# A change to a kernel

A Trainium2 kernel in raw Bass. Each change is traced through the code before it is run; then its result is given, and at the end why.

## The inputs

From the reference program:

~~~python
D_MODEL = 1024
BATCH = 1
SEQ = 512
DEPTH = 2
DEC_BATCH = 1
DEC_SEQ = 32
PAST_LEN = 128
CHUNK = 64
Q_BLOCK = 128
HEAD_DIM = 64
ROPE_THETA = 10000.0
NORM_EPS = 1e-6
A_HEADS = 6
IDX_HEADS = 4
IDX_DIM = 64
TOPK_MAX = 256
B_HEADS = 6
FORGET_BIAS_INIT = 3.0
POOL_WINDOWS = (2, 4, 8, 16)
POOL_GROUPS = 4
POOL_GROUP_DIM = 64
POOL_WIDTH = POOL_GROUPS * POOL_GROUP_DIM
POOL_HIST = max(POOL_WINDOWS) - 1
D_FF = 2816
N_EXPERTS = 8
TOP_K_EXPERTS = 2
D_FF_EXPERT = 1408
N_DENSE = (DEPTH + 1) // 2
N_MOE = DEPTH // 2
IN_SIZES = (A_HEADS * HEAD_DIM, HEAD_DIM, HEAD_DIM, IDX_HEADS * IDX_DIM, IDX_HEADS, IDX_DIM,
            B_HEADS * HEAD_DIM, B_HEADS * HEAD_DIM, B_HEADS * HEAD_DIM, B_HEADS, POOL_WIDTH, 3 * D_MODEL)
IN_SPLITS = tuple(int(v) for v in np.cumsum(IN_SIZES)[:-1])
N_IN = int(sum(IN_SIZES))
kernel_name = 'hybrid_streaming_encoder_step'
~~~

The reference program's inputs, by name, type and shape:

~~~text
x_prompt: float32 [1, 512, 1024]
x_sample: float32 [1, 32, 1024]
cache_a_kvi: float32 [2, 1, 128, 3, 64]
cache_b_kv: float32 [2, 1, 128, 2, 6, 64]
cache_b_logf: float32 [2, 1, 128, 6]
state_c_pool: float32 [2, 1, 15, 256]
c_prompt: float32 [1, 1024]
c_sample: float32 [1, 1024]
ada_w: float32 [2, 1024, 6144]
ada_b: float32 [2, 6144]
norm_mix_g: float32 [2, 1024]
w_in: float32 [2, 1024, 5322]
b_forget: float32 [2, 6]
pool_w: float32 [2, 4, 64, 64]
pool_scale: float32 [2, 256]
w_br_a: float32 [2, 384, 1024]
w_br_b: float32 [2, 384, 1024]
w_br_c: float32 [2, 256, 1024]
w_out: float32 [2, 1024, 1024]
norm_ffn_g: float32 [2, 1024]
ffn_w_gate: float32 [1, 1024, 2816]
ffn_w_up: float32 [1, 1024, 2816]
ffn_w_down: float32 [1, 2816, 1024]
moe_router_w: float32 [1, 1024, 8]
moe_router_b: float32 [1, 8]
moe_w_gate: float32 [1, 8, 1024, 1408]
moe_w_up: float32 [1, 8, 1024, 1408]
moe_w_down: float32 [1, 8, 1408, 1024]
final_norm_g: float32 [1024]
~~~

## The kernel

This version passes the check below. Parts that the changes do not touch are left out, as marked.

~~~python
import numpy as np
import concourse.bass as bass
from concourse import mybir
from concourse.alu_op_type import AluOpType as ALU
from contextlib import ExitStack
FP = mybir.dt.float32
BF = mybir.dt.bfloat16
FR = mybir.dt.float32r
ACT = mybir.ActivationFunctionType
AX = mybir.AxisListType
ds = bass.ds
P = 128
D = 1024
KD = D // P
SEQ, DEC, PAST = 512, 32, 128
NTOK = SEQ + DEC
HALF = NTOK // 2
DEPTH = 2
TILES = SEQ // P + 1
SAMPLE = TILES - 1
HD = 64
# ... lines 22 to 25 left out
K_SAMPLE = min(256, (DEC + PAST) // 4)
NEXP = 8
# ... lines 28 to 34 stand in the diff
AQ, AK, AV, IQ = 0, 384, 448, 512
IW, IK = 768, 772
BQ, BK, BV = 836, 1220, 1604
BF_, CU, GL = 1988, 1994, 2250
# ... lines 39 to 44 left out
NSLOT = 4
SLOT = 2048
V_ADAB, V_NMIX, V_NFFN, V_PSC, V_FIN, V_C, V_ROWS = 0, 48, 56, 64, 66, 74, 90
M_SH1, M_SC1, M_G1, M_SH2, M_SC2, M_G2 = 0, 8, 16, 24, 32, 40
KW = [128, 256, 384, 512, PAST + DEC]
ROWS = [P, P, P, P, DEC]
MOFF = [0, 128, 384, 768, 1280]
MTOT = 1440
KEYS = SEQ + PAST + DEC
KCOL = [0, 0, 0, 0, SEQ]
def tok(t):
    return slice(t * P, t * P + ROWS[t])
def keycol(t):
    return slice(t * P, (t + 1) * P) if t < SAMPLE else slice(SEQ + PAST, KEYS)
class Ring:
    def __init__(self):
        self.n = {"begun": 0, "split": 0}
        self.fills, self.last, self.plan = [0] * NSLOT, [None] * NSLOT, {}
    def phase(self, name, iters, dmas, kind="begun"):
        n, per, after, own, before = len(dmas), [0] * NSLOT, [], [], []
        for j, m in enumerate(dmas):
            per[j % NSLOT] += m
            after.append(per[j % NSLOT])
        for j in range(min(NSLOT, n)):
            mine = [i for i in range(n) if i % NSLOT == j][-1]
            own.append(n - mine if iters > 1 else None)
            before.append(self.last[j])
        self.plan[name] = (kind, self.n[kind], list(self.fills), per, after, n, own, before)
        for s in range(NSLOT):
            self.fills[s] += iters * per[s]
        for j in range(n):
            self.last[j % NSLOT] = (kind, self.n[kind] + (iters - 1) * n + j)
        self.n[kind] += iters * n
    def ghost(self):
        self.n["begun"] += 1
    def full(self, name, it, j):
        _, _, fills, per, after, _, _, _ = self.plan[name]
        return (it * per[j % NSLOT] + (fills[j % NSLOT] + after[j])) * 16
    def value(self, kind, index):
        return index + 2 if kind == "begun" else index * 2 + 2
    def free(self, name, it, j):
        kind, first, _, _, _, n, own, before = self.plan[name]
# ... lines 87 to 94 left out
class Chain:
    def __init__(self, eng, sem):
        self.eng, self.sem, self.base, self.k = eng, sem, 0, 0
    def link(self, ins):
        self.k += 1
        ins.then_inc(self.sem, 1)
        self.eng.wait_ge(self.sem, self.base + self.k)
# ... lines 102 to 107 stand in the diff
def encoder_step(nc, t_in, t_out):
    ring = Ring()
    for L in range(DEPTH):
        ring.phase(("ada", L), 6, [1] * 4)
        ring.phase(("z", L), ZITER, [1] * ZBODY)
        ring.phase(("gates", L), 3, [1] * 4)
# ... lines 114 to 120 stand in the diff
        start += -start % 64
        size = nc.sbuf_usable_end - start - 64
        ctx.enter_context(nc.sbuf_tensor("arena", [P, size // 4], FP))
        place = {"next": start}
        def sb(name, shape, dt=FP, over=None):
            n = int(np.prod(shape[1:])) * (2 if dt == BF else 4)
            n += -n % 32
            if over is None:
                at = place["next"]
                place["next"] += n
                assert place["next"] <= start + size, name
            else:
                at, room = place[over]
                assert n <= room, name
            place[name] = (at, n)
            return nc.alloc_sbuf_tensor_at(name, shape, dt, offset=at)
        def sem(name):
            return ctx.enter_context(nc.semaphore(name))
        xT = sb("xT", [P, KD, NTOK])
        hT = sb("hT", [P, KD, NTOK])
        z = sb("z", [P, TILES, ZW])
        gT = sb("gT", [P, 3 * KD, NTOK])
        slots = sb("slots", [P, NSLOT, SLOT])
        oT = sb("oT", [P, KD, NTOK])
        qk = sb("qk", [P, 1760])
        pp = sb("pp", [P, 2, 2, 512])
        amask = sb("amask", [P, MTOT], BF)
        cmask = sb("cmask", [P, P], BF)
        ident = sb("ident", [P, P])
        identb = sb("identb", [P, P], BF)
        ones = sb("ones", [P, P])
        tri = sb("tri", [P, P])
        cs = sb("cs", [P, TILES, 2, 32])
        past = sb("past", [P, 966])
        vecT = sb("vecT", [P, DEPTH, V_ROWS])
# ... lines 156 to 159 left out
        logf = sb("logf", [P, TILES, BH])
        lft = sb("lft", [P, 3, TILES, BH])
# ... lines 162 to 167 stand in the diff
        rsum = sb("rsum", [P, 2, AH])
        rinv = sb("rinv", [P, 2, AH])
# ... lines 170 to 175 stand in the diff
        score = oTf[:, 0:1312]
# ... lines 177 to 194 left out
        zf = z[:, :, :].rearrange("p t n -> p (t n)")
        sqs = [zf[:, 0:KD * NTOK].rearrange("p (k n) -> p k n", k=KD), hT]
# ... lines 197 to 206 stand in the diff
        def halves(ap):
            return ap.rearrange("p (a n) -> p a n", a=2)
        slot_full = [sem(f"slot_full{s}") for s in range(NSLOT)]
        block_begun = sem("block_begun")
# ... lines 211 to 216 stand in the diff
        vrow_loaded = sem("vrow_loaded")
# ... lines 218 to 225 left out
        x_upd = sem("x_upd")
# ... lines 227 to 240 left out
        pt_ready, pt_evac, pv_done = sem("pt_ready"), sem("pt_evac"), sem("pv_done")
# ... lines 242 to 248 stand in the diff
        y_ready, y_evac = sem("y_ready"), sem("y_evac")
        outs_done, y_sent = sem("outs_done"), sem("y_sent")
        act_chain, dve_chain = sem("act_chain"), sem("dve_chain")
        NZ = ZITER * ZBODY * TILES
# ... lines 253 to 261 stand in the diff
                return [(0, PAST, "past"), (PAST, DEC, SAMPLE)]
# ... lines 263 to 270 left out
        def _(sp):
# ... lines 272 to 280 left out
            for L in range(DEPTH):
# ... lines 282 to 303 left out
                with sp.Fori(0, 2) as it:
                    for j in range(2):
                        dst = cols(j, 256)
                        fill(("branch", L), it, j,
                             [(dst[:, a:b, :], w_br[i][:, :, ds(it * 512 + j * 256, 256)])
                              for i, (a, b) in enumerate(((0, 3), (3, 6), (6, 8)))])
# ... lines 310 to 316 stand in the diff
                            gu = slot.rearrange("p (w k n) -> p w k n", w=2, k=KD)
                            if L == 0:
# ... lines 319 to 325 stand in the diff
                            d0 = (j - FB) * P
                            dst = slot[:, 0:FB * P].rearrange("p (f n) -> p f n", f=FB)
# ... lines 328 to 341 stand in the diff
            sp.wait_ge(y_sent, 32)
            sp.wait_ge(outs_done, 160 * DEPTH)
        @block.gpsimd
        def _(pool):
# ... lines 346 to 358 left out
            for L in range(DEPTH):
# ... lines 360 to 368 left out
                for pre, zz, nt in (("p", z[:, 0:SAMPLE, :], SEQ), ("s", z[0:DEC, SAMPLE:TILES, :], DEC)):
# ... lines 370 to 379 left out
                    pool.dma_start(rows("logf_" + pre).rearrange("(t p) h -> p t h", p=p), lf).then_inc(outs_done, 16)
                    last = nt // P - 1 if nt == SEQ else 0
                    pool.dma_start(rows("pool_" + pre), zz[p - HIST:p, last, CU:CU + PW]).then_inc(outs_done, 16)
                pool.wait_ge(is_ready, 16 * (L + 1))
                pool.memset(qk[0:HD, 512:1024], 0.0).then_inc(poolw_zero, 1)
                pool.dma_start(hist, t_in["state_c_pool"][L, 0]).then_inc(poolw_loaded, 16)
# ... lines 386 to 391 stand in the diff
            def landed(name, it, j):
                pe.wait_ge(slot_full[j % NSLOT], ring.full(name, it, j))
# ... lines 394 to 430 left out
            for L in range(DEPTH):
# ... lines 432 to 654 left out
                if L == 1:
                    for t in range(TILES):
                        for k in range(KD):
# ... lines 658 to 678 stand in the diff
                def split_product(out_pair, buf, nk, rhs, first, last_part, each=None):
                    for k in range(nk):
                        if each:
                            each(k)
                        for h in range(2):
                            c = slice(h * HALF, (h + 1) * HALF)
                            for i, (a, b) in enumerate(((0, 0), (0, 1), (1, 0))):
# ... lines 686 to 692 stand in the diff
                        pe.wait_ge(w_split, it * units + (n0 * units + 2 * j + w + 1))
                    for f in range(FB):
                        q = 2 * (f % 2)
                        if f < 2:
                            pe.wait_ge(x_upd, it * KD + (xu(L, "out") - (1 if f == 0 else 0)))
# ... lines 698 to 707 left out
                    for d in range(KD):
                        if d < 2:
                            pe.wait_ge(hid_ready, it * FB + (n0 * FB + FB - 1))
                        elif d >= 4:
                            pe.wait_ge(x_upd, it * KD + (xu(L, "out") + d - 3))
                        def hid_there(k):
                            if d == 0 and k == FB - FLO - 1:
                                pe.wait_ge(hid_ready, it * FB + (n0 * FB + FB))
                        unit_split(FB + d, 0)
# ... lines 717 to 723 stand in the diff
                for g in range(2):
# ... lines 725 to 732 left out
        def _(act):
            ch = Chain(act, act_chain)
            A = nc.scalar.activation
# ... lines 736 to 762 left out
            for L in range(DEPTH):
# ... lines 764 to 828 left out
                     lambda k, s: mod[:, M_SH2 + k, s:s + 1], 0)
# ... lines 830 to 845 stand in the diff
                        if w == 0:
                            act.wait_ge(slot_full[j % NSLOT], ring.full(("ffn", L), it, j))
                        if j:
                            act.wait_ge(unit_done[w], it * nb + (n0 * nb + j))
                        else:
                            act.wait_ge(x_upd, it * KD + xu(L, "out"))
                        n = KD * P if j < FB else (FLO if w == 0 else FB - FLO) * P
                        c0 = w * (KD * P if j < FB else FLO * P)
                        A(wR[:, w, 0, 0:n], slots[:, j % NSLOT, c0:c0 + n], ACT.Copy).then_inc(w_high, 1)
                    def silu(f):
                        act.wait_ge(unit_done[0], it * nb + (n0 * nb + f + 1))
                        if f >= 2:
                            act.wait_ge(hid_ready, it * FB + (n0 * FB + f - 1))
                        A(halves(sg[f % 2]), pair(2 * (f % 2)), ACT.Silu).then_inc(sg_ready, 1)
                    for j in range(FB + KD):
                        high(j, 0)
# ... lines 862 to 868 stand in the diff
                A(xin[0:ROWS[t], t, g * 512:(g + 1) * 512], ps[0:ROWS[t], i % 8, :], ACT.Copy).then_inc(y_evac, 1)
        @block.vector
        def _(dve):
# ... lines 872 to 896 left out
            for L in range(DEPTH):
# ... lines 898 to 1056 left out
                def residual(pr, k, gate):
                    for s, hh, a, b in ((0, 0, 0, HALF), (0, 1, HALF, SEQ), (1, 1, SEQ, NTOK)):
                        x = xT[:, k, a:b]
                        last = V.scalar_tensor_tensor(x, ps[:, 2 * pr + hh, a - hh * HALF:b - hh * HALF],
                                                      mod[:, gate + k, s:s + 1], x, ALU.mult, ALU.add)
                    last.then_inc(x_upd, 1)
                for d in range(KD):
                    dve.wait_ge(r_ready, KD * L + d + 1)
                    residual(d % 4, d, M_G1)
# ... lines 1066 to 1079 stand in the diff
                        ch.link(V.tensor_tensor(lg[0:r, a:b, :],
                                                ps[0:r, 4, a * NEXP:b * NEXP].rearrange("p (t e) -> p t e", e=NEXP),
# ... lines 1082 to 1085 left out
                    first = pre[:, :, 0:1].to_broadcast([P, TILES, NEXP])
# ... lines 1087 to 1092 left out
                    ch.link(last)
                    ch.link(V.tensor_reduce(c2[:, :, 0:1], gt, AX.X, ALU.add))
# ... lines 1095 to 1106 stand in the diff
                    ch.enter(it, 0, 2 * FB)
                    def low(j, w):
                        dve.wait_ge(w_high, it * units + (n0 * units + 2 * j + w + 1))
                        n = KD * P if j < FB else (FLO if w == 0 else FB - FLO) * P
# ... lines 1111 to 1125 stand in the diff
                        V.tensor_tensor(hidR[:, 1, f, :], hidf, hidR[:, 0, f, :].bitcast(FP), ALU.subtract)\
                            .then_inc(hid_ready, 1)
# ... lines 1128 to 1135 stand in the diff
                        d = j - FB - 1
                        if d >= 0:
                            dve.wait_ge(unit_done[1], it * nb + (n0 * nb + FB + d + 1))
                            dve.wait_ge(x_upd, it * KD + (xu(L, "out") + d))
                            residual((d + 2) % 4, d, M_G2)
# ... lines 1141 to 1148 stand in the diff
          "w_out", "norm_ffn_g", "ffn_w_gate", "ffn_w_up", "ffn_w_down", "moe_router_w", "moe_router_b",
# ... lines 1150 to 1155 left out
def constants():
    ident = np.eye(P, dtype=np.float32)
    tri = np.triu(np.ones((P, P), np.float32))
# ... lines 1159 to 1165 left out
    rope = np.stack([np.cos(ang), np.sin(ang)], axis=2).astype(np.float32).reshape(P, TILES * HD)
    pool = np.zeros((P, 4, 512), np.float32)
    s, t = np.arange(P)[:, None], np.arange(P)[None, :]
    for g, w in enumerate((2, 4, 8, 16)):
# ... lines 1170 to 1173 left out
        pool[:, 2, c] = ((t + P - s) < w).astype(np.float32) / w
# ... lines 1175 to 1181 stand in the diff
    nc = bacc.Bacc("TRN2", target_bir_lowering=False, num_devices=1)
    arrays, t_in, t_out = {}, {}, {}
    consts = constants()
    for name in INPUTS + list(consts):
        a = np.ascontiguousarray(consts[name] if name in consts else inputs[name])
        arrays["in_" + name] = a
        t_in[name] = nc.dram_tensor("in_" + name, a.shape, FP, kind="ExternalInput").ap()
    for name, shape in OUTPUTS:
        t_out[name] = nc.dram_tensor("out_" + name, shape, FP, kind="ExternalOutput").ap()
# ... lines 1191 to 1193 left out
~~~

## The check

Each version is built for the chip and then run in the instruction-level simulator with its race detector on. The run must end, and the outputs must be finite and agree with the reference within bounds. A version can fail by a data race, a semaphore race, a deadlock, NaN or inf, wrong values, a read of memory that it has not written, or a refusal by the build. The simulator fills memory that was never written with NaN and refuses most reads of bytes that still belong to an earlier tile. The race detector takes semaphore waits and drains, with what follows from them, as order. Queue order serves between TensorE's matmuls and transposes, except in the row-tile case below; on another engine it does not order a compute instruction's write after an earlier compute instruction's read, whatever the distance. It also counts as data races, when nothing orders them, two engines on one PSUM bank and 32-partition quadrant, reads included; two matmuls from different row tiles of one tiling mode into one bank and quadrant; and two Pool instructions in which different Q7 cores both read or both write the same 16 partitions, the cores being counted from each operand's start partition. A wait on an engine's compute instruction covers its earlier compute instructions. Most reads of SBUF or PSUM bytes last written under another tensor's name are refused, padding included.

## Change 1, to the kernel above

~~~diff
--- before.py
+++ after.py
@@ -28,7 +28,12 @@
 FEXP = 1408
 FLO = 6
 FB = FEXP // P
-EXPERTS = (2, NEXP)
+HALVES = 2
+TOP = 2
+CAP = 176
+CH = CAP // 2
+MAX_PASS = NEXP + TOP * NTOK // CAP + 1
+NWB = 4
 NORM_EPS = 1e-6
 NEG = -1e30
 LOWEST = -3e38
@@ -102,6 +107,8 @@
     def enter(self, it, start, per):
         self.total = self.base + self.k
         self.base, self.k, self.per = (it - start) * per + self.total, 0, per
+    def after_loop(self, iters, per):
+        self.base, self.k = iters * per + self.total, 0
     def leave(self, iters):
         assert self.k == self.per, (self.k, self.per)
         self.base, self.k = self.total + iters * self.per, 0
@@ -114,7 +121,7 @@
         ring.phase(("branch", L), 2, [3] * 2)
         ring.phase(("out", L), 2, [1] * 2)
         ring.ghost()
-        ring.phase(("ffn", L), EXPERTS[L], [2] * FB + [1] * KD, "split")
+        ring.phase(("ffn", L), HALVES, [2] * FB + [1] * KD, "split")
     ctx = ExitStack()
     with ctx:
         start = nc.sbuf_base
@@ -162,6 +169,8 @@
         bfb = sb("bfb", [P, DEPTH, BH])
         rb = sb("rb", [P, NEXP])
         rw = sb("rw", [P, KD, NEXP])
+        iota = sb("iota", [P, CAP + 2], over="amask")
+        etab = sb("etab", [P, MAX_PASS + 1], mybir.dt.int32, over="cmask")
         m8 = sb("m8", [P, 8])
         stat = sb("stat", [P, 4])
         nmax = sb("nmax", [P, 12])
@@ -170,6 +179,22 @@
         hR = sb("hR", [P, 2, KD, NTOK], FR, over="z")
         hidR = sb("hidR", [P, 2, FB, NTOK], FR, over="gT")
         wR = sb("wR", [P, 2, 2, KD * P], FR, over="hT")
+        hTok = sb("hTok", [P, 2, TILES, D], FR, over="z")
+        g_at = {"next": place["gT"][0], "end": sum(place["gT"])}
+        def over_gates(name, shape, dt):
+            place["_piece"] = (g_at["next"], g_at["end"] - g_at["next"])
+            t = sb(name, shape, dt, over="_piece")
+            g_at["next"] = place[name][0] + place[name][1]
+            return t
+        hg = over_gates("hg", [P, KD, 2, CAP], FR)
+        hidE = over_gates("hidE", [P, 2, FB, CAP], FR)
+        w_extra = over_gates("w_extra", [P, 2, KD * P], FR)
+        pick = over_gates("pick", [P, TILES, CAP], FR)
+        pickT = over_gates("pickT", [CH, 2, NTOK], FR)
+        yR = over_gates("yR", [CH, 2, 2, 2, P], FR)
+        yT = over_gates("yT", [P, 2, CAP], FP)
+        w_pp = sb("w_pp", [P, 2, KD * P], FR, over="pp")
+        wE = [wR[:, 0], wR[:, 1], w_extra[:, :, :], w_pp[:, :, :]]
         xin = z[:, :, 0:D]
         vrow = gT[:, 0, 0:2 * P].rearrange("p (l n) -> p l n", l=2)
         oTf = oT[:, :, :].rearrange("p k n -> p (k n)")
@@ -197,10 +222,22 @@
         zq = 2 * KD * NTOK
         sg = [zf[:, zq + i * NTOK:zq + (i + 1) * NTOK] for i in range(2)]
         hidf = zf[:, zq + 2 * NTOK:zq + 3 * NTOK]
-        gateT = zf[0:NEXP, zq + 3 * NTOK:zq + 4 * NTOK]
-        r0 = zq + 4 * NTOK
-        rt = [zf[:, r0 + 40 * i:r0 + 40 * (i + 1)].rearrange("p (t e) -> p t e", t=TILES) for i in range(8)]
-        gbc = oT
+        ze = 2 * TILES * D
+        sge = [zf[:, ze + i * CAP:ze + (i + 1) * CAP] for i in range(2)]
+        hide = zf[:, ze + 2 * CAP:ze + 3 * CAP]
+        gcomp = zf[:, ze + 3 * CAP:ze + 4 * CAP]
+        r0 = ze + 4 * CAP
+        qf = qk[:, :]
+        rt = [qf[:, 40 * i:40 * (i + 1)].rearrange("p (t e) -> p t e", t=TILES) for i in range(8)]
+        rowno = qf[:, 320:360].rearrange("p (t e) -> p t e", t=TILES)
+        tab = qf[:, 360:360 + 8 * 8]
+        t3 = qf[:, 424:424 + MAX_PASS * NEXP].rearrange("p (n e) -> p n e", e=NEXP)
+        q0 = 424 + MAX_PASS * NEXP
+        epass, cpass, spass = (qf[:, q0 + i * MAX_PASS:q0 + (i + 1) * MAX_PASS] for i in range(3))
+        q1 = q0 + 3 * MAX_PASS
+        rcol, gcol, jcol = qf[:, q1:q1 + TILES], qf[:, q1 + 8:q1 + 8 + TILES], qf[:, q1 + 16:q1 + 18]
+        rowT = qf[0:NEXP, q1 + 24:q1 + 24 + NTOK]
+        rbc = oT
         ps = ctx.enter_context(nc.psum_tensor("ps", [P, 8, 512], FP))
         def pair(i):
             return ps[:, 2 * i:2 * i + 2, 0:HALF]
@@ -211,6 +248,13 @@
         w_high, w_split = sem("w_high"), sem("w_split")
         unit_done = [sem("unit_done0"), sem("unit_done1")]
         h_split = sem("h_split")
+        tokpad, ht_ready, htok_high, htok_ready = sem("tokpad"), sem("ht_ready"), sem("htok_high"), sem("htok_ready")
+        sel_ready, cnt_ready, table_ready = sem("sel_ready"), sem("cnt_ready"), sem("table_ready")
+        pick_ready, pickT_ready = sem("pick_ready"), sem("pickT_ready")
+        gath_ready, gath_evac, gc_ready, gc_evac = sem("gath_ready"), sem("gath_evac"), sem("gc_ready"), sem("gc_evac")
+        yt_ready, yc_ready, ytok_ready, y_high, y_split, sc_ready = (sem("yt_ready"), sem("yc_ready"), sem("ytok_ready"),
+                                                                     sem("y_high"), sem("y_split"), sem("sc_ready"))
+        e_gated, iota_loaded = sem("e_gated"), sem("iota_loaded")
         ada_done = sem("ada_done")
         x_loaded = sem("x_loaded")
         consts_loaded = sem("consts_loaded")
@@ -242,7 +286,7 @@
         o_evac, ot_ready, ot_evac = sem("o_evac"), sem("ot_ready"), sem("ot_evac")
         b_ready, b_evac, m_ready = sem("b_ready"), sem("b_evac"), sem("m_ready")
         r_ready = sem("r_ready")
-        sg_ready, sgg_ready, hid_ready = sem("sg_ready"), sem("sgg_ready"), sem("hid_ready")
+        sg_ready, hid_ready = sem("sg_ready"), sem("hid_ready")
         rl_ready, gate_ready, gt_ready, gt_evac, gb_ready, gb_evac = (sem("rl_ready"), sem("gate_ready"), sem("gt_ready"),
                                                                       sem("gt_evac"), sem("gb_ready"), sem("gb_evac"))
         rexp_in, rexp_out = sem("rexp_in"), sem("rexp_out")
@@ -253,9 +297,9 @@
         NATT = TILES * 2 * AH
         NTM = TILES * 2
         def xu(L, stage):
-            base = sum(KD * (1 + EXPERTS[l]) for l in range(L))
-            return base + {"start": 0, "out": KD, "ffn": KD * (1 + EXPERTS[L])}[stage]
-        fexp_base = [0, EXPERTS[0]]
+            base = sum(KD * (1 + HALVES) for l in range(L))
+            return base + {"start": 0, "out": KD, "ffn": KD * (1 + HALVES)}[stage]
+        fexp_base = [0, HALVES]
         items = [(t, m, h) for t in (SAMPLE, 0, 1, 2, 3) for m in range(2) for h in range(AH)]
         def key_blocks(t):
             if t == SAMPLE:
@@ -310,7 +354,7 @@
                 with sp.Fori(0, 2) as it:
                     for j in range(2):
                         fill(("out", L), it, j, [(cols(j, 256), w_out[:, :, ds(it * 512 + j * 256, 256)])])
-                def ffn_fill(it):
+                def ffn_fill(it, e=None):
                     for j in range(FB + KD):
                         slot = slots[:, j % NSLOT, :]
                         if j < FB:
@@ -319,7 +363,7 @@
                                 srcs = [t_in[n][0].rearrange("(k p) n -> p k n", p=P)[:, :, ds(it * FEXP + j * P, P)]
                                         for n in ("ffn_w_gate", "ffn_w_up")]
                             else:
-                                srcs = [t_in[n][0, ds(it, 1)].rearrange("e (k p) n -> p (e k) n", p=P)[:, :, j * P:(j + 1) * P]
+                                srcs = [t_in[n][0, ds(e, 1)].rearrange("e (k p) n -> p (e k) n", p=P)[:, :, j * P:(j + 1) * P]
                                         for n in ("moe_w_gate", "moe_w_up")]
                             fill(("ffn", L), it, j, [(gu[:, w], srcs[w]) for w in range(2)])
                         else:
@@ -328,14 +372,17 @@
                             if L == 0:
                                 src = t_in["ffn_w_down"][0, ds(it * FEXP, FEXP)].rearrange("(f p) n -> p f n", p=P)
                             else:
-                                src = t_in["moe_w_down"][0, ds(it, 1)].rearrange("e (f p) n -> p (e f) n", p=P)
+                                src = t_in["moe_w_down"][0, ds(e, 1)].rearrange("e (f p) n -> p (e f) n", p=P)
                             fill(("ffn", L), it, j, [(dst, src[:, :, d0:d0 + P])])
                 if L == 0:
-                    for it in range(EXPERTS[0]):
+                    for it in range(HALVES):
                         ffn_fill(it)
                 else:
-                    with sp.Fori(0, EXPERTS[L]) as it:
-                        ffn_fill(it)
+                    sp.wait_ge(table_ready, 1)
+                    passes = sp.value_load(etab[0:1, MAX_PASS:MAX_PASS + 1], min_val=NEXP, max_val=MAX_PASS)
+                    with sp.Fori(0, passes) as it:
+                        expert = sp.value_load(etab[0:1, ds(it, 1)], min_val=0, max_val=NEXP - 1)
+                        ffn_fill(it, expert)
             sp.wait_ge(y_evac, 2 * TILES)
             sp.dma_start(t_out["y_prompt"][0].rearrange("(t p) d -> p t d", p=P), xin[:, 0:SAMPLE, :]).then_inc(y_sent, 16)
             sp.dma_start(t_out["y_sample"][0], xin[0:DEC, SAMPLE, :]).then_inc(y_sent, 16)
@@ -386,6 +433,8 @@
                 pool.wait_ge(poolw_zero, L + 1)
                 for g in range(4):
                     pool.dma_start(poolw[:, g, (g % 2) * HD:(g % 2 + 1) * HD], t_in["pool_w"][L, g]).then_inc(poolw_loaded, 16)
+            pool.wait_ge(ot_evac, DEPTH * NTM)
+            pool.dma_start(iota[:, :], t_in["c_iota"]).then_inc(iota_loaded, 16)
         @block.tensor
         def _(pe):
             mm = nc.tensor.matmul
@@ -658,21 +707,115 @@
                             last = mm(ps[0:ROWS[t], 4, t * NEXP:(t + 1) * NEXP], hT[:, k, tok(t)], rw[:, k, :],
                                       start=(k == 0), stop=(k == KD - 1))
                     last.then_inc(rl_ready, 1)
+                    for i in range(2 * TILES):
+                        t, g = i // 2, i % 2
+                        if i >= 4:
+                            pe.wait_ge(htok_ready, i - 3)
+                        for q in range(4):
+                            last = nc.tensor.transpose(ps[0:ROWS[t], i % 4, q * P:(q + 1) * P], hT[:, 4 * g + q, tok(t)],
+                                                       ident[:, :])
+                        last.then_inc(ht_ready, 1)
+                    pe.wait_ge(sel_ready, 1)
+                    for t in range(TILES):
+                        for q in range(t + 1):
+                            mm(ps[:, 5, t * NEXP:(t + 1) * NEXP], (tri if q == t else ones)[:, :], rt[3][:, q, :],
+                               start=(q == 0), stop=(q == t))
+                    for t in range(TILES):
+                        last = mm(ps[:, 5, TILES * NEXP:(TILES + 1) * NEXP], ones[:, :], rt[3][:, t, :],
+                                  start=(t == 0), stop=(t == TILES - 1))
+                    last.then_inc(cnt_ready, 1)
                     pe.wait_ge(gate_ready, 1)
                     for t in range(TILES):
-                        bank, c0 = (5, t * P) if t < SAMPLE else (6, 0)
-                        last = nc.tensor.transpose(ps[0:NEXP, bank, c0:c0 + ROWS[t]], rt[6][0:ROWS[t], t, :],
+                        bank, c0 = (6, t * P) if t < SAMPLE else (7, 0)
+                        last = nc.tensor.transpose(ps[0:NEXP, bank, c0:c0 + ROWS[t]], rowno[0:ROWS[t], t, :],
                                                    ident[0:ROWS[t], 0:ROWS[t]])
                     last.then_inc(gt_ready, 1)
                     pe.wait_ge(gt_evac, 1)
+                    pe.wait_ge(htok_ready, 2 * TILES)
                     for e in range(NEXP):
                         if e >= 2:
                             pe.wait_ge(gb_evac, e - 1)
                         for h in range(2):
                             last = mm(ps[:, 2 * (e % 2) + h, 0:HALF], ident[0:NEXP, e:e + 1].to_broadcast([NEXP, P]),
-                                      gateT[:, h * HALF:(h + 1) * HALF], start=True, stop=True)
+                                      rowT[:, h * HALF:(h + 1) * HALF], start=True, stop=True)
                         last.then_inc(gb_ready, 1)
                     pe.wait_ge(gb_evac, NEXP)
+                    pe.wait_ge(table_ready, 1)
+                    passes = pe.value_load(etab[0:1, MAX_PASS:MAX_PASS + 1], min_val=NEXP, max_val=MAX_PASS)
+                    U = 2 * (FB + KD)
+                    w0, done0 = HALVES * U, HALVES * (FB + KD)
+                    def gather(n):
+                        pe.wait_ge(pick_ready, n + 1)
+                        for k in range(KD):
+                            b = 4 + k % 2
+                            if k >= 2:
+                                pe.wait_ge(gath_evac, n * KD + (k - 1))
+                            for part in range(2):
+                                for t in range(TILES):
+                                    last = mm(ps[:, b, part * CAP:(part + 1) * CAP], hTok[:, part, t, k * P:(k + 1) * P],
+                                              pick[:, t, :], start=(t == 0), stop=(t == TILES - 1))
+                            last.then_inc(gath_ready, 1)
+                        for t in range(TILES):
+                            last = mm(ps[:, 6, 0:CAP], gcol[:, t:t + 1].to_broadcast([P, P]), pick[:, t, :].bitcast(FP),
+                                      start=(t == 0), stop=(t == TILES - 1))
+                        last.then_inc(gc_ready, 1)
+                    gather(0)
+                    with pe.Fori(0, passes) as it:
+                        def unit(bank, j, w, nk, rhs, first, final):
+                            u = 2 * j + w
+                            pe.wait_ge(w_split, it * U + (w0 + u + 1))
+                            for k in range(nk):
+                                for i, (a, b) in enumerate(((0, 0), (0, 1), (1, 0))):
+                                    last = mm(ps[:, bank, 0:CAP], wE[u % NWB][:, a, k * P:(k + 1) * P], rhs(k, b),
+                                              start=(first and k == 0 and i == 0), stop=(final and k == nk - 1 and i == 2))
+                            last.then_inc(unit_done[0], 1)
+                        pe.wait_ge(gath_evac, (it + 1) * KD)
+                        for f in range(FB):
+                            if f >= 2:
+                                pe.wait_ge(sg_ready, it * FB + (2 * FB + f - 1))
+                            elif f == 0:
+                                pe.wait_ge(x_upd, it * KD + xu(L, "out"))
+                            unit(f % 2, f, 0, KD, lambda k, b: hg[:, k, b, :], True, True)
+                            if f >= 2:
+                                pe.wait_ge(hid_ready, it * FB + (2 * FB + f - 1))
+                            unit(2 + f % 2, f, 1, KD, lambda k, b: hg[:, k, b, :], True, True)
+                        gather(it + 1)
+                        pe.wait_ge(hid_ready, it * FB + 3 * FB)
+                        def to_tokens(d):
+                            pe.wait_ge(yc_ready, it * KD + (d + 1))
+                            if d >= 2:
+                                pe.wait_ge(y_split, it * KD + (d - 1))
+                            for c in range(2):
+                                last = nc.tensor.transpose(ps[0:CH, 2 + d % 2, c * P:(c + 1) * P],
+                                                           yT[:, d % 2, c * CH:(c + 1) * CH], ident[:, :])
+                            last.then_inc(ytok_ready, 1)
+                        def scatter(d):
+                            pe.wait_ge(y_split, it * KD + (d + 1))
+                            if d == 0:
+                                pe.wait_ge(pickT_ready, it + 1)
+                                pe.wait_ge(gath_evac, (it + 1) * KD + KD)
+                                pe.wait_ge(gc_evac, it + 2)
+                            if d >= 2:
+                                pe.wait_ge(x_upd, it * KD + (xu(L, "out") + d - 1))
+                            for h in range(2):
+                                i = 0
+                                for c in range(2):
+                                    for part in range(2):
+                                        last = mm(ps[:, 4 + 2 * (d % 2) + h, 0:HALF], yR[:, d % 2, part, c, :],
+                                                  pickT[:, c, h * HALF:(h + 1) * HALF], start=(i == 0), stop=(i == 3))
+                                        i += 1
+                            last.then_inc(sc_ready, 1)
+                        for d in range(KD + 2):
+                            if d < KD:
+                                if d >= 2:
+                                    pe.wait_ge(yc_ready, it * KD + (d - 1))
+                                unit(d % 2, FB + d, 0, FLO, lambda k, b: hidE[:, b, k, :], True, False)
+                                unit(d % 2, FB + d, 1, FB - FLO, lambda k, b: hidE[:, b, FLO + k, :], False, True)
+                            if 1 <= d <= KD:
+                                to_tokens(d - 1)
+                            if d >= 2:
+                                scatter(d - 2)
+                    continue
                 pe.wait_ge(h_split, KD * (L + 1))
                 if L == 0:
                     pe.wait_ge(m_ready, KD)
@@ -686,7 +829,7 @@
                                 last = mm(ps[:, 2 * out_pair + h, 0:HALF], wR[:, buf, a, k * P:(k + 1) * P], rhs(k, b)[:, c],
                                           start=(first and k == 0 and i == 0), stop=(last_part and k == nk - 1 and i == 2))
                     last.then_inc(unit_done[buf], 1)
-                with pe.Fori(0, EXPERTS[L]) as it:
+                with pe.Fori(0, HALVES) as it:
                     n0 = fexp_base[L]
                     units = 2 * (FB + KD)
                     def unit_split(j, w):
@@ -717,7 +860,7 @@
                         split_product((d + 2) % 4, 0, FLO, lambda k, b: hidR[:, b, k, :], True, False)
                         unit_split(FB + d, 1)
                         split_product((d + 2) % 4, 1, FB - FLO, lambda k, b: hidR[:, b, FLO + k, :], False, True, hid_there)
-            pe.wait_ge(x_upd, xu(DEPTH - 1, "ffn"))
+            pe.wait_ge(x_upd, passes * KD + xu(DEPTH - 1, "out"))
             norm_sums(2 * DEPTH)
             pe.wait_ge(h_ready, KD * (2 * DEPTH + 1))
             for t in range(TILES):
@@ -830,16 +973,77 @@
                 if L == 1:
                     act.wait_ge(rexp_in, 1)
                     A(rt[5], rt[5], ACT.Exp).then_inc(rexp_out, 1)
+                    for i in range(2 * TILES):
+                        t, g = i // 2, i % 2
+                        act.wait_ge(ht_ready, i + 1)
+                        if t == SAMPLE:
+                            act.wait_ge(tokpad, 1)
+                        A(hTok[0:ROWS[t], 0, t, g * 512:(g + 1) * 512], ps[0:ROWS[t], i % 4, :], ACT.Copy)\
+                            .then_inc(htok_high, 1)
                     act.wait_ge(gt_ready, 1)
-                    A(gateT[:, 0:SEQ], ps[0:NEXP, 5, :], ACT.Copy)
-                    A(gateT[:, SEQ:NTOK], ps[0:NEXP, 6, 0:DEC], ACT.Copy).then_inc(gt_evac, 1)
+                    A(rowT[:, 0:SEQ], ps[0:NEXP, 6, :], ACT.Copy)
+                    A(rowT[:, SEQ:NTOK], ps[0:NEXP, 7, 0:DEC], ACT.Copy).then_inc(gt_evac, 1)
                     for e in range(NEXP):
                         act.wait_ge(gb_ready, e + 1)
-                        A(halves(gbc[:, e, :]), pair(e % 2), ACT.Copy).then_inc(gb_evac, 1)
-                if L == 1:
-                    act.wait_ge(rl_ready, 1)
+                        A(halves(rbc[:, e, :]), pair(e % 2), ACT.Copy).then_inc(gb_evac, 1)
+                    act.wait_ge(htok_ready, 2 * TILES)
+                    act.wait_ge(table_ready, 1)
+                    passes = act.value_load(etab[0:1, MAX_PASS:MAX_PASS + 1], min_val=NEXP, max_val=MAX_PASS)
+                    U = 2 * (FB + KD)
+                    w0, done0 = HALVES * U, HALVES * (FB + KD)
+                    def gathered(n):
+                        for k in range(KD):
+                            act.wait_ge(gath_ready, n * KD + (k + 1))
+                            A(hg[:, k, :, :], ps[:, 4 + k % 2, 0:2 * CAP].rearrange("p (a n) -> p a n", a=2), ACT.Copy)\
+                                .then_inc(gath_evac, 1)
+                        act.wait_ge(gc_ready, n + 1)
+                        A(gcomp, ps[:, 6, 0:CAP], ACT.Copy).then_inc(gc_evac, 1)
+                    gathered(0)
+                    with act.Fori(0, passes) as it:
+                        def high(j, w):
+                            u = 2 * j + w
+                            if w == 0:
+                                act.wait_ge(slot_full[j % NSLOT], ring.full(("ffn", L), it, j))
+                            before = u - NWB if u >= NWB else max(v for v in range(U) if v % NWB == u) - U
+                            act.wait_ge(unit_done[0], it * U + (done0 + before + 1))
+                            n = KD * P if j < FB else (FLO if w == 0 else FB - FLO) * P
+                            c0 = w * (KD * P if j < FB else FLO * P)
+                            A(wE[u % NWB][:, 0, 0:n], slots[:, j % NSLOT, c0:c0 + n], ACT.Copy).then_inc(w_high, 1)
+                        def silu(f):
+                            act.wait_ge(unit_done[0], it * U + (done0 + 2 * f + 1))
+                            if f >= 2:
+                                act.wait_ge(hid_ready, it * FB + (2 * FB + f - 1))
+                            A(sge[f % 2], ps[:, f % 2, 0:CAP], ACT.Silu).then_inc(sg_ready, 1)
+                        def y_copy(d):
+                            act.wait_ge(unit_done[0], it * U + (done0 + 2 * (FB + d) + 2))
+                            if d >= 2:
+                                act.wait_ge(ytok_ready, it * KD + (d - 1))
+                            A(yT[:, d % 2, :], ps[:, d % 2, 0:CAP], ACT.Copy).then_inc(yc_ready, 1)
+                        def y_high_part(d):
+                            act.wait_ge(ytok_ready, it * KD + (d + 1))
+                            if d >= 2:
+                                act.wait_ge(sc_ready, it * KD + (d - 1))
+                            A(yR[:, d % 2, 0, :, :], ps[0:CH, 2 + d % 2, 0:2 * P].rearrange("p (c n) -> p c n", c=2),
+                              ACT.Copy).then_inc(y_high, 1)
+                        for j in range(FB + KD):
+                            high(j, 0)
+                            if 1 <= j <= FB:
+                                silu(j - 1)
+                            high(j, 1)
+                            if j == FB:
+                                act.wait_ge(e_gated, (it + 1) * FB)
+                                gathered(it + 1)
+                            d = j - FB
+                            if d >= 1:
+                                y_copy(d - 1)
+                            if d >= 2:
+                                y_high_part(d - 2)
+                        y_copy(KD - 1)
+                        y_high_part(KD - 2)
+                        y_high_part(KD - 1)
+                    continue
                 act.wait_ge(h_split, KD * (L + 1))
-                with act.Fori(0, EXPERTS[L]) as it:
+                with act.Fori(0, HALVES) as it:
                     n0 = fexp_base[L]
                     nb = FB + KD
                     def high(j, w):
@@ -862,7 +1066,7 @@
                         if 1 <= j <= FB:
                             silu(j - 1)
                         high(j, 1)
-            norm(2 * DEPTH, xu(DEPTH - 1, "ffn") - KD, lambda k, s: vecT[:, 0, V_FIN + k:V_FIN + k + 1], None, 0)
+            norm(2 * DEPTH, passes * KD + (xu(DEPTH - 1, "out") - KD), lambda k, s: vecT[:, 0, V_FIN + k:V_FIN + k + 1], None, 0)
             for i in range(2 * TILES):
                 t, g = i // 2, i % 2
                 act.wait_ge(y_ready, i + 1)
@@ -1066,14 +1270,15 @@
                 dve.wait_ge(x_upd, xu(L, "out"))
                 stats(2 * L + 1)
                 dve.wait_ge(outs_done, 160 * (L + 1))
-                for k in range(KD):
+                for k in range(KD if L == 0 else 0):
                     dve.wait_ge(h_ready, KD * (2 * L + 1) + k + 1)
                     ch.link(V.tensor_copy(hR[:, 0, k, :], hT[:, k, :]))
                     V.tensor_tensor(hR[:, 1, k, :], hT[:, k, :], hR[:, 0, k, :].bitcast(FP), ALU.subtract)\
                         .then_inc(h_split, 1)
                 if L == 1:
                     lg, eq, gt, rk, pre, ex, ga, c2 = rt
-                    dve.wait_ge(outs_done, 160 * 2)
+                    V.memset(hTok[:, :, SAMPLE, :], 0.0).then_inc(tokpad, 1)
+                    dve.wait_ge(rl_ready, 1)
                     ch.link(V.memset(lg, 0.0))
                     dve.wait_ge(rl_ready, 1)
                     for a, b, r in ((0, SAMPLE, P), (SAMPLE, TILES, DEC)):
@@ -1095,12 +1300,119 @@
                     ch.link(V.tensor_tensor(rk, rk, c2[:, :, 0:1].to_broadcast([P, TILES, NEXP]), ALU.add))
                     ch.link(V.scalar_tensor_tensor(rk, rk, 2.0, eq, ALU.is_le, ALU.mult))
                     ch.link(V.tensor_tensor(rk, rk, gt, ALU.add))
+                    for a, b in ((DEC, 2 * DEC), (2 * DEC, P)):
+                        last = V.memset(rk[a:b, SAMPLE, :], 0.0)
+                    last.then_inc(sel_ready, 1)
+                    dve.wait_ge(sel_ready, 1)
                     dve.wait_ge(rexp_out, 1)
                     ch.link(V.tensor_tensor(ex, ex, rk, ALU.mult))
                     ch.link(V.tensor_reduce(c2[:, :, 0:1], ex, AX.X, ALU.add))
                     ch.link(V.reciprocal(c2[:, :, 1:2], c2[:, :, 0:1]))
-                    V.tensor_tensor(ga, ex, c2[:, :, 1:2].to_broadcast([P, TILES, NEXP]), ALU.mult).then_inc(gate_ready, 1)
-                with dve.Fori(0, EXPERTS[L]) as it:
+                    ch.link(V.tensor_tensor(ga, ex, c2[:, :, 1:2].to_broadcast([P, TILES, NEXP]), ALU.mult))
+                    for i in range(2 * TILES):
+                        t, g = i // 2, i % 2
+                        dve.wait_ge(htok_high, i + 1)
+                        r, c = ROWS[t], slice(g * 512, (g + 1) * 512)
+                        V.tensor_tensor(hTok[0:r, 1, t, c], ps[0:r, i % 4, :], hTok[0:r, 0, t, c].bitcast(FP), ALU.subtract)\
+                            .then_inc(htok_ready, 1)
+                    dve.wait_ge(cnt_ready, 1)
+                    ch.link(V.scalar_tensor_tensor(rowno, ps[:, 5, 0:TILES * NEXP].rearrange("p (t e) -> p t e", t=TILES),
+                                                   9999.0, rk, ALU.add, ALU.mult))
+                    V.tensor_scalar(rowno, rowno, -10000.0, None, ALU.add).then_inc(gate_ready, 1)
+                    cnt, m1, cumm = tab[:, 0:8], tab[:, 8:16], tab[:, 16:24]
+                    ch.link(V.tensor_copy(cnt, ps[:, 5, TILES * NEXP:(TILES + 1) * NEXP]))
+                    ch.link(V.memset(m1, 1.0))
+                    for c in range(1, -(-NTOK // CAP)):
+                        ch.link(V.scalar_tensor_tensor(m1, cnt, float(c * CAP), m1, ALU.is_gt, ALU.add))
+                    ch.link(V.tensor_tensor_scan(cumm, m1, m1, 0.0, ALU.add, ALU.max))
+                    number = iota[:, 0:MAX_PASS]
+                    dve.wait_ge(iota_loaded, 16)
+                    ch.link(V.tensor_tensor(t3, cumm.unsqueeze(1).to_broadcast([P, MAX_PASS, NEXP]),
+                                            number.unsqueeze(2).to_broadcast([P, MAX_PASS, NEXP]), ALU.is_le))
+                    ch.link(V.tensor_reduce(epass, t3, AX.X, ALU.add))
+                    ch.link(V.tensor_tensor(t3, t3, m1.unsqueeze(1).to_broadcast([P, MAX_PASS, NEXP]), ALU.mult))
+                    ch.link(V.tensor_reduce(spass, t3, AX.X, ALU.add))
+                    ch.link(V.tensor_scalar(epass, epass, float(NEXP - 1), None, ALU.min))
+                    ch.link(V.tensor_tensor(cpass, spass, number, ALU.subtract))
+                    ch.link(V.tensor_scalar(cpass, cpass, float(CAP), None, ALU.mult))
+                    ch.link(V.tensor_copy(etab[:, 0:MAX_PASS], epass))
+                    V.tensor_copy(etab[:, MAX_PASS:MAX_PASS + 1], cumm[:, NEXP - 1:NEXP]).then_inc(table_ready, 1)
+                    dve.wait_ge(table_ready, 1)
+                    passes = dve.value_load(etab[0:1, MAX_PASS:MAX_PASS + 1], min_val=NEXP, max_val=MAX_PASS)
+                    U = 2 * (FB + KD)
+                    w0, done0 = HALVES * U, HALVES * (FB + KD)
+                    def select(n, e):
+                        V.tensor_copy(gcol, ga[:, :, ds(e, 1)].rearrange("p t e -> p (t e)"))
+                        ch.link(V.tensor_scalar(rcol, rowno[:, :, ds(e, 1)].rearrange("p t e -> p (t e)"),
+                                                cpass[:, ds(n, 1)], None, ALU.add))
+                        for t in range(TILES):
+                            last = V.tensor_scalar(pick[:, t, :], iota[:, 0:CAP], rcol[:, t:t + 1], None, ALU.is_equal)
+                        last.then_inc(pick_ready, 1)
+                    dve.wait_ge(gate_ready, 1)
+                    first = dve.value_load(etab[0:1, 0:1], min_val=0, max_val=NEXP - 1)
+                    select(0, first)
+                    dve.wait_ge(gb_evac, NEXP)
+                    with dve.Fori(0, passes) as it:
+                        ch.enter(it, 0, 2 + 2 * FB)
+                        expert = dve.value_load(etab[0:1, ds(it, 1)], min_val=0, max_val=NEXP - 1)
+                        after = dve.value_load(etab[0:1, ds(it + 1, 1)], min_val=0, max_val=NEXP - 1)
+                        def low(j, w):
+                            u = 2 * j + w
+                            dve.wait_ge(w_high, it * U + (w0 + u + 1))
+                            n = KD * P if j < FB else (FLO if w == 0 else FB - FLO) * P
+                            c0 = w * (KD * P if j < FB else FLO * P)
+                            V.tensor_tensor(wE[u % NWB][:, 1, 0:n], slots[:, j % NSLOT, c0:c0 + n],
+                                            wE[u % NWB][:, 0, 0:n].bitcast(FP), ALU.subtract).then_inc(w_split, 1)
+                        def gated(f):
+                            dve.wait_ge(sg_ready, it * FB + (2 * FB + f + 1))
+                            if f == 0:
+                                dve.wait_ge(gc_evac, it + 1)
+                            V.tensor_tensor(sge[f % 2], sge[f % 2], gcomp, ALU.mult).then_inc(e_gated, 1)
+                        def hidden(f):
+                            dve.wait_ge(e_gated, it * FB + (f + 1))
+                            dve.wait_ge(unit_done[0], it * U + (done0 + 2 * f + 2))
+                            ch.link(V.tensor_tensor(hide, ps[:, 2 + f % 2, 0:CAP], sge[f % 2], ALU.mult))
+                            ch.link(V.tensor_copy(hidE[:, 0, f, :], hide))
+                            V.tensor_tensor(hidE[:, 1, f, :], hide, hidE[:, 0, f, :].bitcast(FP), ALU.subtract)\
+                                .then_inc(hid_ready, 1)
+                            dve.wait_ge(hid_ready, it * FB + (2 * FB + f + 1))
+                        def y_low(d):
+                            dve.wait_ge(y_high, it * KD + (d + 1))
+                            V.tensor_tensor(yR[:, d % 2, 1, :, :], ps[0:CH, 2 + d % 2, 0:2 * P].rearrange("p (c n) -> p c n", c=2),
+                                            yR[:, d % 2, 0, :, :].bitcast(FP), ALU.subtract).then_inc(y_split, 1)
+                        def add_out(d):
+                            dve.wait_ge(sc_ready, it * KD + (d + 1))
+                            dve.wait_ge(x_upd, it * KD + (xu(L, "out") + d))
+                            residual(2 + d % 2, d, M_G2)
+                        for j in range(FB + KD):
+                            low(j, 0)
+                            if 1 <= j <= FB:
+                                gated(j - 1)
+                            low(j, 1)
+                            if 1 <= j <= FB:
+                                hidden(j - 1)
+                            if j == 0:
+                                ch.link(V.tensor_scalar(jcol, iota[:, CAP:CAP + 2], cpass[:, ds(it, 1)], None, ALU.subtract))
+                                for c in range(2):
+                                    last = V.tensor_scalar(pickT[:, c, :], rbc[0:CH, ds(expert, 1), :].rearrange("p e n -> p (e n)"),
+                                                           jcol[0:CH, c:c + 1], None, ALU.is_equal)
+                                last.then_inc(pickT_ready, 1)
+                            if j == 2:
+                                dve.wait_ge(gc_ready, it + 1)
+                                select(it + 1, after)
+                            d = j - FB
+                            if d >= 2:
+                                y_low(d - 2)
+                            if d >= 3:
+                                add_out(d - 3)
+                        y_low(KD - 2)
+                        add_out(KD - 3)
+                        y_low(KD - 1)
+                        add_out(KD - 2)
+                        add_out(KD - 1)
+                    ch.leave(0)
+                    continue
+                with dve.Fori(0, HALVES) as it:
                     n0 = fexp_base[L]
                     units = 2 * (FB + KD)
                     nb = FB + KD
@@ -1111,15 +1423,8 @@
                         c0 = w * (KD * P if j < FB else FLO * P)
                         V.tensor_tensor(wR[:, w, 1, 0:n], slots[:, j % NSLOT, c0:c0 + n], wR[:, w, 0, 0:n].bitcast(FP),
                                         ALU.subtract).then_inc(w_split, 1)
-                    def gated(f):
+                    def hidden(f):
                         dve.wait_ge(sg_ready, it * FB + (n0 * FB + f + 1))
-                        V.tensor_tensor(sg[f % 2], sg[f % 2], gbc[:, ds(it, 1), :].rearrange("p e n -> p (e n)"),
-                                        ALU.mult).then_inc(sgg_ready, 1)
-                    def hidden(f):
-                        if L == 1:
-                            dve.wait_ge(sgg_ready, it * FB + f + 1)
-                        else:
-                            dve.wait_ge(sg_ready, it * FB + (n0 * FB + f + 1))
                         dve.wait_ge(unit_done[1], it * nb + (n0 * nb + f + 1))
                         ch.link(V.tensor_tensor(halves(hidf), pair(2 * (f % 2) + 1), halves(sg[f % 2]), ALU.mult))
                         ch.link(V.tensor_copy(hidR[:, 0, f, :], hidf))
@@ -1128,8 +1433,6 @@
                         dve.wait_ge(hid_ready, it * FB + (n0 * FB + f + 1))
                     for j in range(FB + KD):
                         low(j, 0)
-                        if L == 1 and 1 <= j <= FB:
-                            gated(j - 1)
                         low(j, 1)
                         if 1 <= j <= FB:
                             hidden(j - 1)
@@ -1141,8 +1444,9 @@
                     dve.wait_ge(unit_done[1], it * nb + (n0 * nb + FB + KD))
                     dve.wait_ge(x_upd, it * KD + (xu(L, "out") + KD - 1))
                     residual((KD + 1) % 4, KD - 1, M_G2)
-                ch.leave(EXPERTS[L])
-            dve.wait_ge(x_upd, xu(DEPTH - 1, "ffn"))
+                ch.leave(HALVES)
+            dve.wait_ge(x_upd, passes * KD + xu(DEPTH - 1, "out"))
+            ch.after_loop(passes, 2 + 2 * FB)
             stats(2 * DEPTH)
 INPUTS = ["x_prompt", "x_sample", "cache_a_kvi", "cache_b_kv", "cache_b_logf", "state_c_pool", "c_prompt", "c_sample",
           "ada_w", "ada_b", "norm_mix_g", "w_in", "b_forget", "pool_w", "pool_scale", "w_br_a", "w_br_b", "w_br_c",
@@ -1175,7 +1479,9 @@
         pool[0:DEC, 3, g * DEC:(g + 1) * DEC] = (here / w - ident)[0:DEC, 0:DEC]
         hs, ht = np.arange(HIST)[:, None], np.arange(DEC)[None, :]
         pool[0:HIST, 3, P + g * DEC:P + (g + 1) * DEC] = ((ht + HIST - hs) < w).astype(np.float32) / w
-    return {"c_ident": ident, "c_tri": tri, "c_rope": rope, "c_pool": pool}
+    iota = np.concatenate([np.broadcast_to(np.arange(CAP), (P, CAP)), np.arange(P)[:, None], np.arange(P)[:, None] + CH],
+                          axis=1).astype(np.float32)
+    return {"c_iota": iota, "c_ident": ident, "c_tri": tri, "c_rope": rope, "c_pool": pool}
 def kernel(**inputs):
     import concourse.bacc as bacc
     from concourse.bass_utils import run_bass_kernel_spmd
~~~

### Trace

1. The hunks in order:
 - Constants: CAP 176, CH 88, MAX_PASS 8+6+1 = 15, NWB 4. `after_loop` is added to `Chain`.
 - ring: the ffn phase uses HALVES.
 - Buffers: `iota` over amask, `etab` over cmask, `hTok` over z, seven pieces over gT, `w_pp` over pp. `rt`, `rowno`, the tables and `rowT` move into qk, and `rbc` is oT.
 - New semaphores for tokens, counts, table, gather, scatter.
 - SP: fills with an expert index read from `etab`, dynamic trip count.
 - Pool: DMA of `iota` after `ot_evac`.
 - PE: transposes of hT into banks 0-3, counts in bank 5, row numbers in banks 6-7, then gather, units and scatter.
 - ACT: `hTok` high part, `rbc`, `gathered`, the expert loop.
 - DVE: padding memsets, row numbers, tables, `select`, the expert loop. L == 0 loses its gated path.
 - Host: `c_iota`.

2. Do the overlays fit? The gT pieces in floats are 2816 + 3872 + 2048 + 880 + 1088 + 1024 + 352 = 12080, against 24·544 = 13056. `w_pp` is 2048 floats, as pp is. `iota` is 178·4 = 712 bytes in amask's 2880. `etab` is 64 bytes in cmask's 256. In qk, t3 ends at 544, q1 is 589 and rowT ends at 613 + 544 = 1157, below 1760. `hTok` takes 10240 floats, and gcomp ends at 10944. ZW stands in a left-out line, but the old `r0` region in z ended at 4·... = 8704 + 4·544 + 320 = 11200 floats, so 10944 fits.

3. Is z still being sent out when ACT first writes `hTok`? ACT passes `act.wait_ge(rexp_in, 1)` first. DVE raises that only in the router work, after `dve.wait_ge(outs_done, 160 * (L + 1))`. The order follows through DVE, so this closes.

4. Token transposes: i = 0..3 fill banks 0..3. i = 4 waits for `htok_ready` 1, raised by DVE after ACT's copy of bank 0; i = 9 waits for 6, that is i = 5, bank 1. Each bank goes PE, ACT, DVE, PE. The sample padding is set by `V.memset(hTok[:, :, SAMPLE, :], 0.0).then_inc(tokpad, 1)`; ACT waits for it at t == SAMPLE and DVE's later write follows `htok_high`. Whether the builder takes a float32r memset is not shown; nothing printed refuses it.

5. Counts: for tile t the sum over q = 0..t gives an inclusive rank in bank 5. Complete groups follow each other in one bank, and the Trainium skill's PSUM page says a first matmul clears written-bits of the bank, not data, so the finished columns stay. `rowno` = (rank + 9999)·rk − 10000 is rank − 1 where selected and −10000 elsewhere. The padding rows of the sample tile must count nothing, so DVE runs:
 `for a, b in ((DEC, 2 * DEC), (2 * DEC, P)): last = V.memset(rk[a:b, SAMPLE, :], 0.0)`.
 Starts 32 and 64 with 32 and 64 partitions cover rows 32..127. `sel_ready` is waited for on DVE before rk is read.

6. What do those zero rows do to the gates? After the memsets DVE runs, over all 128 partitions and all five tiles:
 `V.tensor_tensor(ex, ex, rk, ALU.mult)`: in rows 32..127 of tile 4 ex is exp of a finite logit difference (lg was memset to 0.0 there), times 0, giving 0 in all eight columns.
 `V.tensor_reduce(c2[:, :, 0:1], ex, AX.X, ALU.add)`: the sum is 0.
 `V.reciprocal(c2[:, :, 1:2], c2[:, :, 0:1])`: 1/0, which is inf.
 `V.tensor_tensor(ga, ex, c2[:, :, 1:2].to_broadcast(...), ALU.mult)`: 0·inf, which is NaN.
 In the old order nothing zeroed rk, so the padding rows kept a positive sum. No epsilon or memset of c2 or ga stands between these lines, all of which are printed. The left-out lines 1087 to 1092 come before the memsets and cannot change this.

7. Does the NaN stay in unused rows? `select` copies `gcol` from `ga[:, :, ds(e, 1)]`, all partitions. The gate gather is
 `mm(ps[:, 6, 0:CAP], gcol[:, t:t + 1].to_broadcast([P, P]), pick[:, t, :].bitcast(FP), ...)`.
 It contracts over 128 partitions, and at t = 4 rows 32..127 carry NaN against a pick of 0. NaN·0 is NaN, so all 176 columns of bank 6 become NaN, then `gcomp`, `sge`, `hide`, `hidE`, `yT`, and through `residual` xT. The outputs y_prompt and y_sample follow. Even without that path, inf already stands in c2.

8. The table: m1 is 1 plus the thresholds passed at 176, 352 and 528; cumm is its running sum. At pass n, spass is the start pass of the expert and cpass = (start − n)·CAP. `rcol` = rowno + cpass gives the column inside the chunk, and `jcol` = j − cpass matches `rbc`. The total is at most 8 + 6 = 14 passes, so `ds(it + 1, 1)` reaches index 14 at most at run time. How the builder bounds index 15 of `cpass` from MAX_PASS is not shown.

9. Rowno broadcast: the transposes put four tiles in bank 6 and 32 columns in bank 7; ACT evacuates both before `gt_evac`. `rbc` uses banks 0-3 after `htok_ready` 10, alternating pairs behind `gb_evac`. Bank 5 is reused by gather only after `table_ready`, which follows DVE's reads of it. No conflict.

10. Expert loop, first trip: U = 38, w0 = 76, done0 = 38. `unit_done[0]` received 19 per half in L == 0, so 38 is its base; `w_high` and `w_split` stand at 76. ACT's `high(0, 0)` has before = 36 − 38 = −2 and waits for 37, already met. Unit 4 waits for 39, unit 0 of this pass. `high(1, 1)` is unit 3, before = −3, wait 36: met.
 Gather(1) waits for `pick_ready` 2, which DVE raises at j == 2 after `gc_ready` 1. PE raised that in gather(0), so no cycle appears. Bank 4 and bank 5 in gather(1) k = 0, 1 were evacuated, since PE waited for `gath_evac` 8 at the pass's start. Gather(1)'s `gcomp` overwrite waits for `e_gated` 11, which DVE reaches without gather(1).

11. Scatter: d = 0 uses banks 4 and 5 after `gath_evac` (it+1)·8 + 8 and `gc_evac` it + 2. d = 2 reuses them after x_upd of d = 0. The next pass's gather runs after all eight scatters, and banks 4-7 were last read by `residual`; its opening wait on `x_upd` it·KD + xu("out") covers the previous pass. yR and yT alternate behind `sc_ready` and `ytok_ready`. This closes.

12. Iota: Pool loads it after all `ot_evac` increments; DVE waits for `iota_loaded` 16 before its first use. The DVE side closes on the printed lines.

13. Weighing: the synchronisation traced closes, and the row arithmetic is right for real tokens. The fault is certain on every schedule: zeroing rk in the sample tile's padding makes the gate's denominator 0 there, its reciprocal inf and the gate NaN, before the first gather. The remaining doubts, a float32r memset and the static bound of `cpass`, are only possible refusals. The forecast is that inf or NaN appears on the way at the router's reciprocal and gate product and spreads to the outputs.

Verdict before the run: it produces NaN or inf (chance of passing: 4 in 100).

### Result

The version was refused by the build.

~~~text
AssertionError: memset: ap has dtype dt.float32r, which MEMSET cannot write (the compiler back end fails NEFF generation with NCC_IXCG864, an ISA check); memset a float32 bitcast of the access pattern instead, ap.bitcast(dt.float32), which fills it with the constant's float32 bits (a float32r matmul truncates the low 12 mantissa bits of whatever the tile holds)
  line 1497, in kernel: encoder_step(nc, t_in, t_out)
  line 1074, in encoder_step: @block.vector
  line 1280, in _: V.memset(hTok[:, :, SAMPLE, :], 0.0).then_inc(tokpad, 1)
~~~

## Trying a fix

The builder says that MEMSET cannot write dt.float32r. Line 1280 is `V.memset(hTok[:, :, SAMPLE, :], 0.0).then_inc(tokpad, 1)`, a line of change 1, which declares `hTok` as FR; lines 1497 and 1074 only lead there. Step 4 raised this doubt without deciding it. The padding rows still need zeros, since `gather` contracts all 128 partitions, so the memset must stay, on a float32 bitcast; zero has the same bits. The other printed memsets write float32 tensors. The refusal hid step 6's fault, which the lines bear out: zeroed `rk` rows 32..127 of the sample tile give a denominator of 0, then inf, then 0·inf in `ga`. A floor of 1e-30 before the reciprocal keeps it finite and leaves the counts' zero rows alone.

~~~diff
--- before.py
+++ after.py
@@ -1278,5 +1278,5 @@
                 if L == 1:
                     lg, eq, gt, rk, pre, ex, ga, c2 = rt
-                    V.memset(hTok[:, :, SAMPLE, :], 0.0).then_inc(tokpad, 1)
+                    V.memset(hTok[:, :, SAMPLE, :].bitcast(FP), 0.0).then_inc(tokpad, 1)
                     dve.wait_ge(rl_ready, 1)
                     ch.link(V.memset(lg, 0.0))
@@ -1308,4 +1308,5 @@
                     ch.link(V.tensor_tensor(ex, ex, rk, ALU.mult))
                     ch.link(V.tensor_reduce(c2[:, :, 0:1], ex, AX.X, ALU.add))
+                    ch.link(V.tensor_scalar(c2[:, :, 0:1], c2[:, :, 0:1], 1e-30, None, ALU.max))
                     ch.link(V.reciprocal(c2[:, :, 1:2], c2[:, :, 0:1]))
                     ch.link(V.tensor_tensor(ga, ex, c2[:, :, 1:2].to_broadcast([P, TILES, NEXP]), ALU.mult))
~~~

The memset now has a float32 view of the same bytes, as the message asks. Padding gates become 0·1e30 = 0, while real denominators are far above the floor. The added link stands before `ch.enter`, so it enters the total and leaves the loop's count of 24 untouched. The build stopped early, so later lines are untried: the bound of `cpass` at `it + 1` and the rearranged `ga` and `rowno` slices may still be refused. A pass is somewhat likelier than not. Chance of passing: 57 in 100.

The patched version was refused by the build.

~~~text
IndexError: For AP AP { tensor: Py(0x7f429e01dda0), offset: Int(559), ap: BoxedI64Pairs([[1760, 128], [1, 15]]), const_val: None, runtime_checks: RuntimeChecks(None), dep_tracking_offset: None }, index DynSlice(start=RuntimeValue(val=BinaryOp(left=RuntimeValue(val=RegisterHandles(handles=(RegisterHandle(name="DVE_DVE___fori_12390_i_snap_12393", engine=DVE),)), min_val=0, max_val=14, guaranteed_mod_val=0, out_of_modulus=1), right=RuntimeValue(val=1, min_val=1, max_val=1, guaranteed_mod_val=0, out_of_modulus=1), op=add), min_val=1, max_val=15, guaranteed_mod_val=0, out_of_modulus=1), size=1, step=1), with start_max=15, for dimension 1 is out of range [0, 15). This range may be overly conservative - you can refine it with nc.s_assert_within/ge/le()
  line 1498, in kernel: encoder_step(nc, t_in, t_out)
  line 1074, in encoder_step: @block.vector
  line 1403, in _: select(it + 1, after)
[cut]
~~~

### A second try, on top of the first

The first try's cause was right: the build now passes line 1280 and stops at a bound it had hidden, the one step 8 left open. The message names an access at offset 559, 15 columns wide: q0 = 544 plus 15 is `cpass`. In `select(it + 1, after)` the DVE loop variable may reach 14, since `passes` has max_val MAX_PASS = 15, so the start may reach 15; the message's end is cut. Change 1 set that loose bound. An expert's extra passes are at most its count over CAP, rounded down; 1088 selections give at most 6, so `passes` is at most 14. Stating MAX_PASS - 1 on DVE, the only engine indexing `cpass`, makes the top index 14, which is written; `etab` has 16 columns. A wider `cpass` would add an unwritten column.

~~~diff
--- before.py
+++ after.py
@@ -1340,5 +1340,5 @@
                     V.tensor_copy(etab[:, MAX_PASS:MAX_PASS + 1], cumm[:, NEXP - 1:NEXP]).then_inc(table_ready, 1)
                     dve.wait_ge(table_ready, 1)
-                    passes = dve.value_load(etab[0:1, MAX_PASS:MAX_PASS + 1], min_val=NEXP, max_val=MAX_PASS)
+                    passes = dve.value_load(etab[0:1, MAX_PASS:MAX_PASS + 1], min_val=NEXP, max_val=MAX_PASS - 1)
                     U = 2 * (FB + KD)
                     w0, done0 = HALVES * U, HALVES * (FB + KD)
~~~

With `passes` at most 14 on DVE, `it + 1` is at most 14 and fits `cpass`; the limit follows from the counts, so no run exceeds it. `select(0, first)` has already been traced, so its rearranged slices are accepted. Untried are the rest of the DVE loop, the chain after it, the rest of the build and the whole simulated run, where an overlay race over left-out readers could show. The traced waits close, which makes passing somewhat likelier than failing. Chance of passing: 64 in 100.

The patched version passed the check.

The run confirms that the build takes the float32 view and the tighter bound, and that the patched kernel, not run on a chip, meets the check. The patch cures both refusals and gives up nothing of the change. The second try changes only the bound that DVE declares: the passes loaded and the columns read stay the same. Its limit of 14 needs two selected experts per token, which is formed partly in left-out lines. The NaN rests on the code. That real denominators lie far above the floor is only likely, since their formation is partly left out. SP, PE and ACT could state the same bound.

## Why change 1 failed

Two rules of the builder decide the case, and both come from its messages. The first, on the dtype that a memset may write, is met while the Python code emits the vector block, so neither values nor order play a part. Before the change the printed memsets had float32 targets, and no `hTok` existed.

The second is that a dynamic index is judged by its declared range, not by the values that a run would give. The old vector loop had a fixed trip count and used its own index `it` on the eight rows of `gbc`; the change reads one entry ahead, at `it + 1`, in a loop whose trip count is loaded.

The zero denominator of the padding rows is a third fault by the arithmetic of step 6. Before the change nothing printed zeroed `rk` there, so the sum most likely stayed positive; how `rk` is formed is partly left out.

On a chip. The build refuses this version, so no program exists and nothing reaches a chip.

The trace in hindsight. Step 13 went wrong. Step 4 had quoted the deciding line and left its question open with "nothing printed refuses it"; step 13 then ranked the refusal as only possible, below the fault in the values. The code pointed at the question: other float32r tiles are written by copies, activations, `tensor_tensor` and `tensor_scalar`, and DVE reads float32r operands through a bitcast to FP where it subtracts them. That does not state the ban, so a raised chance of refusal was within reach, not a proof.

Step 8 saw the other doubt, and the second run met it. It had the total of 14 passes at hand but left open what the builder does with the looser declared one; comparing the two was enough to raise that chance as well.

Steps 6 and 7 follow from the printed lines, but no run reached them without the floor, so step 13's certainty about the first failure was misplaced: a refusal comes before any value. Step 1 says that L == 0 loses its gated path; the removed call of `gated` stood under `if L == 1`, so L == 0 had none to lose.

To carry over. When a change moves a buffer to float32r or adds one, check each memset that targets it: the build refuses a float32r memset output and takes a float32 bitcast. For a dynamic index, check the declared maximum, offset included, against the size of the dimension indexed, whatever values a run can give; where the values keep a tighter bound, declare it. An operand of which nothing printed tells whether the build takes it is an open risk of refusal, to be weighed before any fault in the values.
